# A change to a kernel

A Trainium2 kernel in Tile. Each change is traced through the code before it is run; then its result is given, and at the end why.

## The inputs

From the reference program:

~~~python
D_MODEL = 1024
BATCH = 1
SEQ = 1024
DEPTH = 1
HEAD_DIM = 64
HEADS_PER_GROUP = 8
DILATED_GROUPS = ((128, 1), (512, 4), (2048, 16))
N_GROUPS = len(DILATED_GROUPS)
N_ATTN_HEADS = N_GROUPS * HEADS_PER_GROUP
ATTN_W = N_ATTN_HEADS * HEAD_DIM
ATTN_OUT_W = HEADS_PER_GROUP * HEAD_DIM
BLOCK = 128
REL_BUCKETS = 32
REL_MAX_DISTANCE = 2048
CONV_CHANNELS = D_MODEL
CONV_WIDTH = 31
FFN_HIDDEN = -(-8 * D_MODEL // (3 * 256)) * 256
IN_W = 3 * ATTN_W + 2 * CONV_CHANNELS + 2 * D_MODEL
RMS_EPS = 1e-6
LN_EPS = 1e-5
NEG_INF = -1e30
GRID_W = 64
CTX_LEN = 256
DN_HEADS = 4
DN_HEAD_DIM = 128
DN_WIDTH = DN_HEADS * DN_HEAD_DIM
SHORT_CONV = 5
CHUNK = 64
POOL_GROUPS = 4
POOL_WINDOWS = (2, 4, 8, 16)
POOL_WIDTH = D_MODEL - DN_WIDTH
POOL_GROUP_DIM = POOL_WIDTH // POOL_GROUPS
MIX_WIDTH = DN_WIDTH + POOL_WIDTH
D_FF = 128 * ((8 * D_MODEL // 3 + 127) // 128)
FFN_CONV = 3
N_MOD = 6
NORM_EPS = 1e-6
Q_OFF = 0
K_OFF = DN_WIDTH
V_OFF = 2 * DN_WIDTH
Z_OFF = 3 * DN_WIDTH
def setup_inputs(seed=0):
    out = dict(first_inputs(seed))
    for name, value in second_inputs(seed + 1).items():
        if name != "x":
            out[name + "_2"] = value
    return out
def setup_inputs(seed=0):
    import zlib
    import numpy as np
    out = dict(_drawn_inputs(seed))
    spreads = {}
    factors = {'b_glu': 2.982,
     'b_conv_ln': 3.563,
     'ctx_2': 8.0,
     'c_ctx_2': 8.0,
     'b_mod_2': 3.167,
     'g_pre_mix_2': 5.62,
     'g_post_mix_2': 6.984,
     'g_pre_ffn_2': 4.368,
     'g_post_ffn_2': 6.555,
     'a_log_2': 5.176,
     'o_norm_2': 8.0,
     'pool_scale_2': 7.162}
    for name, (base, spread) in spreads.items():
        noise = np.random.default_rng([zlib.crc32(name.encode()), seed]).standard_normal(out[name].shape)
        drawn = base * np.exp(spread * noise) if base else spread * noise
        out[name] = jnp.asarray(drawn.astype(out[name].dtype))
    for name, factor in factors.items():
        out[name] = (out[name] * factor).astype(out[name].dtype)
    return out
~~~

## The kernel

This version passes the check below. Parts that the changes do not touch are left out, as marked.

~~~python
import math
from types import SimpleNamespace
from contextlib import ExitStack, contextmanager
import numpy as np
import concourse.bass as bass
import concourse.tile as tile
from concourse import mybir
from concourse.masks import make_identity
F32 = mybir.dt.float32
F32R = mybir.dt.float32r
AF = mybir.ActivationFunctionType
ALU = mybir.AluOpType
AX = mybir.AxisListType
PSUM = bass.MemoryType.PSUM
DRAM = bass.MemoryType.DRAM
ADD, SUB, MUL = ALU.add, ALU.subtract, ALU.mult
S = 1024
D = 1024
DIL = (1, 4, 16)
NEG = -1e30
FG = (4, 3, 3, 3, 3, 3, 3)
NYA = 6
BS = 16 * 128 + 16
CH = 8 * BS
NHID = 22
CTX = 256
WINDOWS = (2, 4, 8, 16)
COLS = {}
# ... lines 29 to 37 left out
NCOLS = _n
class Kern:
    def __init__(self, tc, es, I, out, dbg=None):
        self.tc, self.nc, self.I, self.out, self.dbg = tc, tc.nc, I, out, dbg
        p = lambda name, bufs, **kw: es.enter_context(tc.tile_pool(name=name, bufs=bufs, **kw))
        self.const = p("const", 1)
        self.big = p("big", 54)
        self.wr = p("wr", 3)
        self.ws = p("ws", 4)
        self.tmp = p("tmp", 4)
        self.small = p("small", 4)
        self.psm = p("psm", 4, space=PSUM)
        self.dram = p("dram", 1, space=DRAM)
        self.tags = {}
    def a(self, dt=F32, name="a"):
        return self.big.tile([128, 512], dt, tag="a", name=name)
    def t(self, name="t", tag=None, bufs=4):
        if name in self.tags:
            return self.ph.tile([128, 512], F32, tag=name, name=name, bufs=self.tags[name])
        if tag is None:
            return self.tmp.tile([128, 512], F32, tag="t", name=name)
        return self.upool.tile([128, 512], F32, tag=tag, name=name, bufs=bufs)
    @contextmanager
    def phase(self, **tags):
        old = getattr(self, "ph", None), self.tags
        with self.tc.tile_pool(name="ph", bufs=1) as self.ph:
            self.tags = tags
            yield
        self.ph, self.tags = old
    def sm(self, n, name="sm"):
        return self.small.tile([128, n], F32, tag=f"sm{n}", name=name)
    def px(self, name="px", tag="x"):
        return self.psx.tile([128, 512], F32, tag=tag, name=name)
    @contextmanager
    def banks(self, **tags):
        with self.tc.tile_pool(name="psx", bufs=1, space=PSUM) as pool:
            self.psx = SimpleNamespace(tile=lambda shape, dt, tag, name: pool.tile(shape, dt, tag=tag, name=name, bufs=tags[tag]))
            yield
    def pm(self, name="pm"):
        return self.psm.tile([128, 512], F32, tag="m", name=name)
    def col(self, name, i):
        o = COLS[name][0] + i
        return self.cols[:, o:o + 1]
    def free(self, where):
        print("FREE", where, tile.free_sbuf_bytes_per_partition(self.tc))
    @contextmanager
    def later(self, n):
        self.tc.cur_priority += n
        yield
        self.tc.cur_priority -= n
    def dump(self, name, ap):
        if self.dbg is not None and name in self.dbg:
            self.nc.sync.dma_start(self.dbg[name], ap)
    def wload(self, src, nk=4):
        nc = self.nc
        n = nk * 128
        raw = self.wr.tile([128, 512], F32, tag="wr", name="raw")
        hi = self.ws.tile([128, 512], F32R, tag="wh", name="whi")
        lo = self.ws.tile([128, 512], F32R, tag="wl", name="wlo")
        nc.sync.dma_start(raw[:, :n], src)
        nc.scalar.activation(hi[:, :n], raw[:, :n], AF.Copy)
        nc.gpsimd.tensor_tensor(out=lo[:, :n], in0=raw[:, :n], in1=hi[:, :n].bitcast(F32), op=SUB)
        return hi, lo
    def lin(self, src, acts, ns=(0, 1), order=None, ncol=512):
        nc = self.nc
        order = order or list(range(len(acts)))
# ... lines 104 to 116 left out
        return ps
    def split(self, src, eng=None):
        nc = self.nc
        hi, lo = self.a(F32R, "hi"), self.a(F32R, "lo")
        nc.scalar.activation(hi, src, AF.Copy)
        (eng or nc.vector).tensor_tensor(out=lo, in0=src, in1=hi.bitcast(F32), op=SUB)
        return hi, lo
    def addsq(self, acc, src, first):
        nc = self.nc
        if first:
            nc.scalar.activation(acc, src, AF.Square)
        else:
            sq = self.t("sq")
            nc.scalar.activation(sq, src, AF.Square)
            nc.vector.tensor_tensor(out=acc, in0=acc, in1=sq, op=ADD)
# ... lines 132 to 147 left out
    def setup(self):
        nc, c = self.nc, self.const
        self.cols = c.tile([128, NCOLS], F32, name="cols")
        nc.sync.dma_start(self.cols, self.I["cols"])
        self.ident = c.tile([128, 128], F32, name="ident")
        make_identity(nc, self.ident)
        self.ones = c.tile([128, 128], F32, name="ones")
        nc.vector.memset(self.ones, 1.0)
        self.mean = c.tile([128, 128], F32, name="mean")
        nc.vector.memset(self.mean, 1.0 / D)
        self.mhalf = c.tile([128, 16], F32, name="mhalf")
        nc.vector.memset(self.mhalf, -0.5)
        self.hb = c.tile([128, 16], F32, name="hb")
        o = COLS["b_glu"][0]
        nc.vector.tensor_scalar(out=self.hb, in0=self.cols[:, o:o + 16], scalar1=0.5, scalar2=None, op0=MUL)
        self.mod, self.modc = c.tile([128, 48], F32, name="mod"), c.tile([128, 16], F32, name="modc")
        self.gs1, self.gsc, self.gs2, self.gp1, self.gp2 = (c.tile([128, 8], F32, name=n) for n in ("gs1", "gsc", "gs2", "gp1", "gp2"))
        self.hon = c.tile([128, 1], F32, name="hon")
        nc.vector.tensor_scalar(out=self.hon, in0=self.col("o_norm_2", 0), scalar1=0.5, scalar2=None, op0=MUL)
        self.hln = c.tile([128, 8], F32, name="hln")
        o = COLS["b_conv_ln"][0]
        nc.vector.tensor_scalar(out=self.hln, in0=self.cols[:, o:o + 8], scalar1=0.5, scalar2=None, op0=MUL)
    def bias_vectors(self):
        nc = self.nc
        tab = self.small.tile([32, 24], F32, tag="tab", name="tab")
        nc.sync.dma_start(tab, self.I["rel_bias_table"])
        self.vec = []
        for g in range(3):
# ... lines 176 to 183 left out
            d = self.dram.tile([8, 128, 384], F32, name=f"vec{g}")
# ... lines 185 to 187 left out
    def load_in(self):
        nc, I = self.nc, self.I
        self.xn = xn = []
        for n in range(2):
            xn.append([self.a(name="x") for _ in range(8)])
            for k in range(8):
                nc.sync.dma_start(xn[n][k], I["xT"][k, :, n * 512:(n + 1) * 512])
# ... lines 195 to 207 left out
    def glu(self, i):
        nc, I = self.nc, self.I
        up = self.upool.tile([128, 1056], F32, tag="up", name="up")
# ... lines 211 to 221 left out
        with self.later(6000):
            cv = self.upool.tile([128, 1024], F32, tag="cv", name="cv", bufs=1)
# ... lines 224 to 237 left out
    def order(self, g, ps, n, tiles):
        if g == 0:
            return [(ps, tiles[n])]
        dil = DIL[g]
        m = 512 // dil
        v = ps.rearrange("p (m c) -> p c m", c=dil)
        hc = dil // 2
        return [(v[:, ct * hc:(ct + 1) * hc, :],
                 tiles[ct].rearrange("p (c b m) -> p c b m", c=hc, b=2)[:, :, n, :]) for ct in range(2)]
    def proj(self, g, mtile, scale):
        nc = self.nc
        tiles = [self.a(name="qk0"), self.a(name="qk1")]
        for n, p in enumerate(self.lin(self.I["w_in"][mtile], self.h)):
            for s, d in self.order(g, p, n, tiles):
                nc.scalar.activation(d, s, AF.Copy, scale=scale)
        return tiles
# ... lines 254 to 294 left out
    def attn_block(self, g, hh, b, keys, q, k, v, bias):
# ... lines 296 to 299 left out
        st = self.ost.tile([128, 4, 66], F32, tag="st", name="st")
# ... lines 301 to 345 left out
    def zgate(self, m0, m, zd):
        nc = self.nc
        for n, p in enumerate(self.lin(self.I["w_in"][m0 + m], self.h)):
            t = self.t("z")
            nc.scalar.activation(t, p, AF.Tanh, scale=0.5)
            nc.sync.dma_start(zd[m, n], t)
# ... lines 352 to 373 left out
    def merge_heads(self):
        nc = self.nc
        self.oT = [[(self.a(F32R, "oh"), self.a(F32R, "ol")) for _ in range(2)] for _ in range(4)]
        for t in range(8):
            O = self.ost.tile([128, 3, 8, 66], F32, tag="O", name="O", bufs=2)
            for g in range(3):
                nc.sync.dma_start(O[:, g].rearrange("p h d -> p (h d)"), self.od[g][t * 128:(t + 1) * 128, :])
            M, L, E = (self.small.tile([128, 3, 8], F32, tag=f"mg{x}", name="mg") for x in range(3))
# ... lines 382 to 410 left out
    def mixer_out(self):
        nc, I = self.nc, self.I
        p1 = [[None, None] for _ in range(8)]
        for m in range(8):
            for n, p in enumerate(self.lin(I["w_attn_out"][m], self.oT)):
                th = self.t("za")
                nc.sync.dma_start(th, self.zad[m, n])
                p1[m][n] = self.yp.tile([128, 512], F32, tag="y", name="p1")
# ... lines 419 to 454 left out
    def dense_out(self, wname, acts, gpost, xsrc, xdst, finish, order=None):
        nc = self.nc
        for n in range(2):
            acc = self.t("acc")
            ys = []
            for m in range(8):
                p, = self.lin(self.I[wname][m], acts, (n,), order)
                y = self.a(name="y")
                nc.scalar.activation(y, p, AF.Copy)
                self.addsq(acc, p, m == 0)
                ys.append(y)
            self.after(ys, n, acc, gpost, xsrc, xdst, finish)
    def ffn(self, h, win, wout, hidden, gpost, xsrc, xdst, finish, background=None):
        nc, I = self.nc, self.I
# ... lines 469 to 471 left out
        es = ExitStack()
        for gi, gn in enumerate(FG):
# ... lines 474 to 479 left out
            for n in range(2) if last else (None,):
                acc = self.t("acc") if last else None
                for m in range(8):
                    ns = (0, 1) if n is None else (n,)
                    for nn, p in zip(ns, self.lin(I[wout][m, :, i0 * 128:(i0 + gn) * 128], hid, ns)):
                        if gi == 0:
                            ys[m][nn] = self.a(name="y") if 2 * m + nn < NYA else self.yp.tile([128, 512], F32, tag="y", name="y")
# ... lines 487 to 513 left out
    def block1(self):
        nc, I, tc = self.nc, self.I, self.tc
        dt = lambda name, shape: self.dram.tile(shape, F32, name=name)
        self.s0d = dt("s0d", [4, 2, 128, 128])
        self.x1d, self.x2d = dt("x1d", [8, 2, 128, 512]), dt("x2d", [8, 2, 128, 512])
        with ExitStack() as es:
            es.enter_context(self.banks(x=4))
            es.enter_context(self.phase(mo=1, mo2=1))
            self.upool = es.enter_context(tc.tile_pool(name="upool", bufs=2))
            self.ost = es.enter_context(tc.tile_pool(name="ost", bufs=2))
            cs = es.enter_context(tc.tile_pool(name="cs", bufs=1))
            self.csum = [cs.tile([128, 512], F32, name=f"csum{n}") for n in range(2)]
# ... lines 526 to 548 left out
        half = lambda d: (lambda k, n: d[k, n])
        h2, fin = self.norm_to(lambda k: self.col("g_pre_ffn", k))
        with ExitStack() as es:
            es.enter_context(self.banks(x=4))
            es.enter_context(self.phase(acc=3, acc2=2, xr=4, sq=2))
            self.yp = es.enter_context(tc.tile_pool(name="yp", bufs=16))
            self.free("mix")
            mg = self.mixer_out()
            self.dense_out("w_mix_out", mg, lambda k: self.col("g_post_mix", k),
                           lambda k, n: I["xT"][k, :, n * 512:(n + 1) * 512], half(self.x1d), fin)
        with ExitStack() as es:
            es.enter_context(self.banks(x=3, g=1))
            self.yp = es.enter_context(tc.tile_pool(name="yp", bufs=16 - NYA))
            self.gp = es.enter_context(tc.tile_pool(name="gpc", bufs=1))
            self.h3, fin3 = self.norm_to(lambda k: self.gs1[:, k:k + 1], lambda k: self.mod[:, k:k + 1])
            self.ffn(h2, "w_ffn_in", "w_ffn_out", self.swiglu, lambda k: self.col("g_post_ffn", k),
                     half(self.x1d), half(self.x2d), fin3, self.condition())
    def norm_to(self, gain, shift=None):
        nc = self.nc
        h = [[None, None] for _ in range(8)]
        def fin(xs, n, rb):
            for k in range(8):
                x = xs[k]
                nc.vector.scalar_tensor_tensor(out=x, in0=x, scalar=gain(k), in1=rb, op0=MUL, op1=MUL)
                if shift is None:
                    h[k][n] = self.split(x)
                else:
                    h[k][n] = self.split_add(x, shift(k))
        return h, fin
    def split_add(self, x, shift, n=512):
        nc = self.nc
        hi, lo = self.a(F32R, "hi"), self.a(F32R, "lo")
        nc.scalar.activation(hi[:, :n], x[:, :n], AF.Identity, bias=shift, scale=1.0)
        nc.vector.scalar_tensor_tensor(out=lo[:, :n], in0=x[:, :n], scalar=shift, in1=hi[:, :n].bitcast(F32), op0=ADD, op1=SUB)
        return hi, lo
    def condition(self):
        yield
        with self.tc.tile_pool(name="cp", bufs=1) as self.cp:
            yield from self.modulation()
        with self.tc.tile_pool(name="dpc", bufs=1) as self.dp:
            yield from self.context()
    def modulation(self):
        nc, I = self.nc, self.I
        cc = []
        for i in range(2):
            t = self.cp.tile([128, 1024], F32, name=f"c{i}")
            src = I["cc"]
            nc.sync.dma_start(t, bass.AP(tensor=src.tensor, offset=src.offset + i * 1024, ap=[[0, 128], [1, 1024]]))
            th = self.cp.tile([128, 1024], F32, tag="wm", name="th", bufs=2)
            nc.scalar.activation(th, t, AF.Tanh, scale=0.5)
            nc.vector.tensor_scalar(out=th, in0=th, scalar1=0.5, scalar2=0.5, op0=MUL, op1=ADD)
            nc.vector.tensor_tensor(out=t, in0=t, in1=th, op=MUL)
            cc.append(t)
        for j in range(48):
            w = self.cp.tile([128, 1024], F32, tag="wm", name="wm", bufs=2)
            nc.sync.dma_start(w, I["w_mod"][j])
            for i in ((1, 0) if j < 16 else (0,)):
                dst = (self.mod, self.modc)[i]
                junk = w if i == 0 else self.cp.tile([128, 1024], F32, tag="junk", name="junk")
# ... lines 608 to 612 left out
        tt = nc.vector.tensor_tensor
        tt(out=self.mod, in0=self.mod, in1=self.cols[:, o:o + 48], op=ADD)
        tt(out=self.modc, in0=self.modc, in1=self.cols[:, o:o + 16], op=ADD)
        gcol = lambda name: self.cols[:, COLS[name][0]:COLS[name][0] + 8]
        stt = nc.vector.scalar_tensor_tensor
        stt(out=self.gs1, in0=self.mod[:, 8:16], scalar=1.0, in1=gcol("g_pre_mix_2"), op0=ADD, op1=MUL)
# ... lines 619 to 622 left out
    def pool_proj(self):
        nc, I = self.nc, self.I
        for n in range(2):
            for gi in range(4):
                p, = self.lin(I["w_in_2"][17 + gi], self.h3, (n,))
                u = self.t("u")
                nc.scalar.activation(u, p, AF.Copy)
                nc.sync.dma_start(self.pud[gi, n], u)
    def pool_mixer(self, marks):
        nc, I, tc = self.nc, self.I, self.tc
        marks = [marks[i] for i in (4, 5, 6, 7)]
        for gi, w in enumerate(WINDOWS):
            hw, cw = w // 2, 64 + w
            p1 = self.bp.tile([128, 16, 80], F32, tag="p1", name="p1")
            p2 = self.bp.tile([128, 32, 64], F32, tag="p2", name="p2")
            nc.gpsimd.memset(p1[:, :, 0:hw], 0.0)
            nc.gpsimd.memset(p1[:, :, hw + 64:cw], 0.0)
            nc.gpsimd.memset(p2[:, 0:hw, :], 0.0)
            nc.gpsimd.memset(p2[:, hw + 16:w + 16, :], 0.0)
            us = []
            for n in range(2):
                u = self.bp.tile([128, 512], F32, tag="u", name="u", bufs=6)
                nc.sync.dma_start(u, self.pud[gi, n])
                nc.scalar.activation(p1[:, 8 * n:8 * n + 8, hw:hw + 64], u.rearrange("p (r c) -> p r c", c=64), AF.Copy)
                us.append(u)
            eng = nc.vector if gi < 1 else nc.gpsimd
            s, ln = 1, cw
            while s < w:
                ln -= s
                eng.tensor_tensor(out=p1[:, :, 0:ln], in0=p1[:, :, 0:ln], in1=p1[:, :, s:s + ln], op=ADD)
                s *= 2
            ic = self.inv[:, gi, 16:80]
            eng.tensor_tensor(out=p2[:, hw:hw + 16, :], in0=p1[:, :, 0:64],
                              in1=ic[:, None, :].to_broadcast([128, 16, 64]), op=MUL)
            s, ln = 1, 16 + w
            while s < w:
                ln -= s
                eng.tensor_tensor(out=p2[:, 0:ln, :], in0=p2[:, 0:ln, :], in1=p2[:, s:s + ln, :], op=ADD)
                s *= 2
            ir = self.inv[:, gi, 0:16]
            pw = self.bp.tile([128, 128], F32, tag="pw", name="pw")
            nc.sync.dma_start(pw, I["pool_w"][gi])
            ys = []
            v = p2[:, 0:16, :]
            eng.tensor_tensor(out=v, in0=v, in1=ir[:, :, None].to_broadcast([128, 16, 64]), op=MUL)
            for n in range(2):
                u = us[n]
                eng.tensor_tensor(out=u, in0=v[:, 8 * n:8 * n + 8, :].rearrange("p r c -> p (r c)"), in1=u, op=SUB)
                ps = self.px("pw")
                with tc.issue_after(marks[gi][0]), tc.issue_after(marks[gi][1]):
                    nc.tensor.matmul(ps, pw, u, start=True, stop=True)
                    nc.scalar.activation(u, ps, AF.Copy, scale=self.col("pool_scale_2", gi))
                nc.sync.dma_start(self.pod[gi, n], u)
    def dn_consts(self):
        nc, I, pool = self.nc, self.I, self.dp
        self.tri = [pool.tile([128, 128], F32, name=f"tri{d}") for d in range(2)]
        self.dmask = [pool.tile([128, 128], F32, name=f"dmask{d}") for d in range(2)]
        self.mmask = pool.tile([128, 4, 64], F32, name="mmask")
        for d in range(2):
            nc.sync.dma_start(self.tri[d], I["tri"][d])
            nc.sync.dma_start(self.dmask[d], I["dmask"][d])
        nc.sync.dma_start(self.mmask, I["mmask"])
        self.ad = pool.tile([128, 2, 8], F32, name="ad")
        src = I["ad"]
        nc.sync.dma_start(self.ad.rearrange("p a b -> p (a b)"),
                          bass.AP(tensor=src.tensor, offset=src.offset, ap=[[0, 128], [1, 16]]))
        nc.scalar.activation(self.ad[:, 0, :], self.ad[:, 0, :], AF.Exp)
        nc.vector.tensor_scalar(out=self.ad[:, 0, :], in0=self.ad[:, 0, :], scalar1=-1.0, scalar2=None, op0=MUL)
    def dn_dram(self):
        self.ub = [self.dram.tile([16, CH], F32, name=f"ub{i}") for i in range(3)]
        self.bd = [[self.dram.tile([16, CH], F32, name=f"bd{i}{j}") for j in range(2)] for i in range(3)]
    def dn_zero(self, t):
        nc = self.nc
        z = self.t("zero")
        nc.gpsimd.memset(z, 0.0)
        for c in range(4):
            nc.sync.dma_start(t[4 * c:4 * c + 4, :16384].rearrange("u (r c) -> r u c", c=128), z.rearrange("p (u c) -> p u c", u=4))
    @staticmethod
    def diag16(t, u0, n):
        return bass.AP(tensor=t.tensor, offset=t.offset + u0 * CH, ap=[[BS, 8 * n], [128, 16], [1, 16]])
    def gates(self, acts, nch, pool, tag):
        nc, I = self.nc, self.I
        ncol = min(nch * 128, 512)
        for n, p in enumerate(self.lin(I["w_in_2"][16], acts, range(nch * 128 // ncol), None, ncol)):
            gT = self.t("gT")
            nc.scalar.activation(gT[:16, :ncol], p[:16, :ncol], AF.Copy)
            if n == 0:
                ps = self.px("gt")
            for b in range(ncol // 128):
                c = n * ncol // 128 + b
                nc.tensor.transpose(ps[:, c * 16:(c + 1) * 16], gT[:16, b * 128:(b + 1) * 128], self.ident[:16, :16])
        T = lambda name: pool.tile([128, nch, 8], F32, name=name + tag)
        G = pool.tile([128, nch, 16], F32, name="G" + tag)
        nc.vector.tensor_copy(G.rearrange("p c g -> p (c g)"), ps[:, :nch * 16])
        ts, tt, stt = nc.vector.tensor_scalar, nc.vector.tensor_tensor, nc.vector.scalar_tensor_tensor
        beta, x, e, s, s2, pl, g = (T(n) for n in ("beta", "gx", "ge", "gs", "gs2", "gpl", "gg"))
# ... lines 719 to 723 left out
        nc.scalar.activation(e, e, AF.Exp, scale=-1.0)
# ... lines 725 to 742 left out
        for i, (lhs, src) in enumerate(((self.tri, g1), (self.tri, g2), ((self.ones, self.ones), g1), ((self.ones, self.ones), g2))):
# ... lines 744 to 746 left out
        D4 = lambda name: pool.tile([128, 2, nch, 4], F32, name=name + tag)
        f = lambda t: t.rearrange("p d c h -> p (d c h)")
        c1, c2, eg, neg, kd, et, bt = (D4(n) for n in ("c1", "c2", "eg", "neg", "kd", "et", "bt"))
# ... lines 750 to 762 left out
        rows = self.dram.tile([3, 2 * w, 128], F32, name=f"rows{tag}")
# ... lines 764 to 770 left out
        return dict(c1=c1, c2=c2, eg=eg, neg=neg, kd=kd, et=et, bt=bt, rows=rows, nch=nch)
    def row_bcast(self, gt, i, d, h, c0, cn, name):
        r = self.t(name)
        src = gt["rows"]
        nc = self.nc
        off = src.offset + ((i * 2 + d) * gt["nch"] + c0) * 4 * 128 + h * 128
        nc.sync.dma_start(r[:, :cn * 128].rearrange("p (c i) -> p c i", i=128),
                          bass.AP(tensor=src.tensor, offset=off, ap=[[0, 128], [512, cn], [1, 128]]))
        return r
    def qkv(self, mt, acts, ntok):
        nc = self.nc
        cp = self.dp.tile([128, ntok + 4], F32, tag="cpad", name="cpad", bufs=2 if ntok > 512 else 1)
# ... lines 783 to 790 left out
        for n in range(nh):
            y = self.a(name="yT")[:, :ncol]
            b = n * ncol
            nc.vector.tensor_scalar(out=y, in0=cp[:, b:b + ncol], scalar1=self.cols[:, o:o + 1], scalar2=None, op0=MUL)
            for j in range(1, 5):
                nc.vector.scalar_tensor_tensor(out=y, in0=cp[:, b + j:b + j + ncol], scalar=self.cols[:, o + j:o + j + 1],
                                               in1=y, op0=MUL, op1=ADD)
            th = self.dp.tile([128, ncol], F32, tag="th2", name="th", bufs=2)
            nc.scalar.activation(th, y, AF.Tanh, scale=0.5)
            nc.vector.scalar_tensor_tensor(out=y, in0=th, scalar=1.0, in1=y, op0=ADD, op1=MUL)
            out.append(y)
        return out
    def to_tok(self, y, w):
        ps = self.px("tt")
        for b in range(w // 128):
            self.nc.tensor.transpose(ps[:, b * 128:(b + 1) * 128], y[:, b * 128:(b + 1) * 128], self.ident)
        return ps
    def l2(self, y, w, scale):
# ... lines 809 to 812 left out
        junk = self.dp.tile([128, w], F32, tag="th2", name="junk", bufs=2)
        for b in range(nb):
            nc.scalar.activation(junk[:, b * 128:(b + 1) * 128], ps[:, b * 128:(b + 1) * 128], AF.Square, accum_out=ss[:, b:b + 1])
        nc.vector.tensor_scalar(out=ss[:, :nb], in0=ss[:, :nb], scalar1=4e-6, scalar2=None, op0=ADD)
        nc.gpsimd.tensor_tensor(out=r[:, :nb], in0=ss[:, :nb], in1=self.mhalf[:, :nb], op=ALU.pow)
        if scale != 1.0:
            nc.vector.tensor_scalar(out=r[:, :nb], in0=r[:, :nb], scalar1=scale, scalar2=None, op0=MUL)
        tok = self.a(name="tok")
        v = lambda t: t[:, :w].rearrange("p (b d) -> p b d", d=128)
        nc.vector.tensor_tensor(out=v(tok), in0=v(ps), in1=r[:, :nb, None].to_broadcast([128, nb, 128]), op=MUL)
        p2 = self.to_tok(tok, w)
        fT = self.a(name="fT")
        nc.scalar.activation(fT[:, :w], p2[:, :w], AF.Copy)
        return tok, fT
    def head_data(self, h, acts, ntok, with_q):
        nc = self.nc
        w = min(ntok, 512)
        R = dict(kt=[], kT=[], vt=[], qT=[])
# ... lines 831 to 835 left out
        for y in self.qkv(8 + h, acts, ntok):
            ps = self.to_tok(y, w)
            v = self.a(name="vt")
            nc.scalar.activation(v[:, :w], ps[:, :w], AF.Copy, scale=0.5)
            R["vt"].append(v)
        yield
# ... lines 842 to 845 left out
    def dn_prep(self, h, R, gt, with_q, ub, bd):
        nc = self.nc
        nch = gt["nch"]
        cg = min(nch, 4)
        ng = nch // cg
        w = cg * 128
        V = lambda t: t[:, :w].rearrange("p (c i) -> p c i", i=128)
        T4 = lambda tag, bufs: self.dp.tile([128, w], F32, tag=tag, name=tag, bufs=bufs)
        U, A, X, T = ({} for _ in range(4))
        for g in range(ng):
            kT = R["kT"][g]
            kk = self.px("kk")
            for c in range(cg):
                cs = slice(c * 128, (c + 1) * 128)
                nc.tensor.matmul(kk[:, cs], kT[:, cs], kT[:, cs], start=True, stop=True)
            if with_q:
                kq = self.px("kq")
                for c in range(cg):
                    cs = slice(c * 128, (c + 1) * 128)
                    nc.tensor.matmul(kq[:, cs], kT[:, cs], R["qT"][g][:, cs], start=True, stop=True)
            for d in range(2):
                E = self.row_bcast(gt, 0, d, h, g * cg, cg, "E")
                F = self.row_bcast(gt, 1, d, h, g * cg, cg, "F")
                B = self.row_bcast(gt, 2, d, h, g * cg, cg, "B")
                for c in range(cg):
                    cs = slice(c * 128, (c + 1) * 128)
                    nc.vector.scalar_tensor_tensor(out=E[:, cs], in0=E[:, cs], scalar=gt["c1"][:, d, g * cg + c, h:h + 1],
                                                   in1=self.dmask[d], op0=SUB, op1=ADD)
                    nc.vector.scalar_tensor_tensor(out=E[:, cs], in0=F[:, cs], scalar=gt["c2"][:, d, g * cg + c, h:h + 1],
                                                   in1=E[:, cs], op0=SUB, op1=ADD)
                nc.scalar.activation(E[:, :w], E[:, :w], AF.Exp)
                nc.gpsimd.tensor_tensor(out=B[:, :w], in0=B[:, :w], in1=E[:, :w], op=MUL)
                u = T4("U", 6 if ng > 1 else 2)
                nc.vector.tensor_tensor(out=u, in0=kk[:, :w], in1=B[:, :w], op=MUL)
                U[d, g] = u
                u0 = d * nch + g * cg
                nc.sync.dma_start(ub[u0:u0 + cg, :16384].rearrange("u (j i) -> j u i", i=128), V(u))
                if with_q:
                    a = T4("A", 2)
                    nc.vector.tensor_tensor(out=a, in0=kq[:, :w], in1=E[:, :w], op=MUL)
                    nc.sync.dma_start(self.dnd["A"][h, d, g], a)
        sy, Y, N0 = (self.dp.tile([128, 16, 16], F32, tag=n, name=n, bufs=1) for n in ("sy", "Y", "N0"))
        tm = self.dp.tile([128, 15, 15], F32, tag="tm", name="tm", bufs=1)
        m = 8 * nch
        if nch == 8:
            parts, dmas = [slice(0, 128)], [(slice(0, 128), 0, 16)]
        else:
            parts = [slice(64 * d, 64 * d + m) for d in range(2)]
            dmas = [(parts[d], d * nch, nch) for d in range(2)]
        for p, u0, n in dmas:
            nc.sync.dma_start(sy[p], self.diag16(ub, u0, n))
        nc.vector.tensor_scalar(out=N0[0:m], in0=sy[0:m].rearrange("p r c -> p c r"), scalar1=-1.0, scalar2=None, op0=MUL)
        nc.vector.tensor_scalar(out=N0[64:64 + m], in0=sy[64:64 + m], scalar1=-1.0, scalar2=None, op0=MUL)
        for p in parts:
            nc.gpsimd.memset(Y[p], 0.0)
            nc.gpsimd.memset(Y[p].rearrange("p r c -> p (r c)")[:, ::17], 1.0)
        for i in range(1, 16):
            for p in parts:
                n = p.stop - p.start
                nc.vector.tensor_tensor(out=tm[p, 0:i, 0:i], in0=N0[p, i, None, 0:i].to_broadcast([n, i, i]),
                                        in1=Y[p, 0:i, 0:i].rearrange("p j c -> p c j"), op=MUL)
                nc.vector.tensor_reduce(out=Y[p, i, 0:i], in_=tm[p, 0:i, 0:i], op=ADD, axis=AX.X)
        for p in parts:
            nc.vector.tensor_copy(sy[p], Y[p].rearrange("p r c -> p c r"))
        for i, (f, b) in enumerate(((Y, sy), (sy, Y))):
            for d, src in ((0, f), (1, b)):
                nc.sync.dma_start(self.diag16(bd[i], d * nch, nch), src[64 * d:64 * d + m])
        yield
        units = [(d, g) for g in range(ng) for d in range(2)]
        for d, g in units:
            T[d, g], X[d, g] = T4("T", 2 * ng), T4("X", 2 * ng)
            u0 = d * nch + g * cg
            for t, src in ((T[d, g], bd[0]), (X[d, g], bd[1])):
                nc.sync.dma_start(V(t), src[u0:u0 + cg, :16384].rearrange("u (j i) -> j u i", i=128))
        for lv in range(3):
            for d, g in units:
                self.dn_merge(lv, d, cg, U[d, g], T[d, g], X[d, g])
                if lv == 2:
                    bt = gt["bt"][:, d, g * cg:(g + 1) * cg, h]
                    nc.gpsimd.tensor_tensor(out=V(X[d, g]), in0=V(X[d, g]), in1=bt[:, :, None].to_broadcast([128, cg, 128]), op=MUL)
                    if with_q:
                        nc.sync.dma_start(self.dnd["X"][h, d, g], X[d, g])
                yield
        return X
    def dn_merge(self, lv, d, cg, U, T, X):
        nc = self.nc
        w = cg * 128
        bank = self.px("mg", "g")
        G = self.dp.tile([128, w], F32, tag="G", name="G", bufs=4 if cg == 4 else 2)
        if lv == 2:
            a, b = (slice(0, 64), slice(64, 128))[::1 - 2 * d]
            at = lambda c, s: slice(c * 128 + s.start, c * 128 + s.stop)
            for c in range(cg):
                nc.tensor.matmul(bank[b, c * 64:c * 64 + 64], U[a, at(c, b)], T[a, at(c, a)], start=True, stop=True)
            nc.scalar.activation(G[b, :cg * 64], bank[b, :cg * 64], AF.Copy, scale=-1.0)
            for c in range(cg):
                nc.tensor.matmul(bank[a, 256 + c * 64:320 + c * 64], G[b, c * 64:c * 64 + 64], X[b, at(c, b)], start=True, stop=True)
            nc.scalar.activation(X[a, :].rearrange("p (c i) -> p c i", i=128)[:, :, b],
                                 bank[a, 256:256 + cg * 64].rearrange("p (c i) -> p c i", i=64), AF.Copy)
            return
        bs = (16, 32)[lv]
        nq = 64 // bs
        cols = lambda t, odd: t.rearrange("p (q two b) -> p q two b", two=2, b=bs)[:, :, odd, :]
        one = lambda t, c, odd: cols(t[:, c * 128:(c + 1) * 128], odd)
        sel, oth = d, 1 - d
        half = lambda i: bank[:, i * 256:i * 256 + cg * 64].rearrange("p (q b) -> p q b", b=bs)
        for c in range(cg):
            nc.tensor.matmul(half(0)[:, c * nq:(c + 1) * nq], U[:, c * 128:(c + 1) * 128], one(T, c, sel), start=True, stop=True)
        nc.gpsimd.memset(G, 0.0)
        mk = self.mmask[:, 2 * d + lv, :].rearrange("p (q b) -> p q b", b=bs)
        v4 = lambda t: t.rearrange("p (c q) b -> p c q b", c=cg)
        nc.vector.tensor_tensor(out=v4(cols(G, sel)), in0=v4(half(0)), in1=mk[:, None].to_broadcast([128, cg, nq, bs]), op=MUL)
        for c in range(cg):
            nc.tensor.matmul(half(1)[:, c * nq:(c + 1) * nq], G[:, c * 128:(c + 1) * 128], one(X, c, oth), start=True, stop=True)
        nc.vector.tensor_tensor(out=cols(X, oth), in0=cols(X, oth), in1=half(1), op=ADD)
        tp = bank
        for c in range(cg):
            nc.tensor.transpose(tp[:, c * 128:(c + 1) * 128], X[:, c * 128:(c + 1) * 128], self.ident)
        nc.scalar.activation(T, tp[:, :w], AF.Copy)
    def dn_scan(self, h, d, R, gt, X, A, S, out):
        nc = self.nc
        nch = gt["nch"]
        cg = min(nch, 4)
        Q = lambda tag, bufs=4 if out is not None else 2: self.dp.tile([128, 128], F32, tag=tag, name=tag, bufs=bufs)
        for c in (range(nch) if d == 0 else range(nch - 1, -1, -1)):
            g, cs = c // cg, slice((c % cg) * 128, (c % cg) * 128 + 128)
            col = lambda n: gt[n][:, d, c, h:h + 1]
            kdt = Q("kdt")
            nc.scalar.activation(kdt, R["kt"][g][:, cs], AF.Copy, scale=col("kd"))
            pa = self.pm("pa")
            if S is None:
# ... lines 977 to 982 left out
            vn = Q("vn")
            act = nc.scalar.activation(vn, pa[:, 128:256], AF.Copy)
            nc.tensor.matmul(pa[:, 256:384], kdt, vn, start=True, stop=True)
            Sn = Q("S", 16 if out is not None else 3)
# ... lines 987 to 990 left out
            if out is not None:
# ... lines 992 to 998 left out
                else:
                    nc.scalar.activation(o, po[:, 0:128], AF.Copy, scale=col("eg"))
                    seen.add(c)
                nc.vector.tensor_tensor(out=o, in0=o, in1=po[:, 128:256], op=ADD)
                self.last = pe.ins, act.ins
            S = Sn
            yield S
    def scan_both(self, h, R, gt, X, A, S0, out):
        its = [self.dn_scan(h, d, R, gt, X, A, S0[d], out) for d in range(2)]
        S = [None, None]
        for _ in range(gt["nch"]):
            for d in range(2):
                S[d] = next(its[d])
            yield
        return S
    def context(self):
        nc, I = self.nc, self.I
        self.dn_consts()
        acc = self.t("acc")
        def load(k):
            x = self.dp.tile([128, CTX], F32, tag="cx", name="cx", bufs=3)
            nc.sync.dma_start(x, I["ctxT"][k])
            return x
# ... lines 1022 to 1032 left out
        for k in range(8):
            x = load(k)
            nc.vector.scalar_tensor_tensor(out=x, in0=x, scalar=self.gsc[:, k:k + 1], in1=rb[:, :CTX], op0=MUL, op1=MUL)
            hi, lo = (self.dp.tile([128, CTX], F32R, name=f"hc{k}{i}") for i in range(2))
            nc.scalar.activation(hi, x, AF.Identity, bias=self.modc[:, k:k + 1], scale=1.0)
            nc.vector.scalar_tensor_tensor(out=lo, in0=x, scalar=self.modc[:, k:k + 1], in1=hi.bitcast(F32), op0=ADD, op1=SUB)
            hc.append([(hi, lo)])
        yield
        gt = self.gates(hc, 2, self.dp, "c")
        yield
        for h in range(4):
            R = yield from self.head_data(h, hc, CTX, False)
            yield
            X = yield from self.dn_prep(h, R, gt, False, self.ub[0], self.bd[0])
            S = yield from self.scan_both(h, R, gt, X, None, [None, None], None)
# ... lines 1048 to 1050 left out
    def drain(g):
        while True:
            try:
                next(g)
            except StopIteration as e:
                return e.value
    def delta(self):
        nc, I = self.nc, self.I
        gt = self.gtx = self.gates(self.h3, 8, self.gp, "x")
        for h in range(4):
            R = self.drain(self.head_data(h, self.h3, S, True))
            for key in ("kt", "kT", "vt", "qT"):
                for g in range(2):
                    nc.sync.dma_start(self.dnd[key][h, g], R[key][g])
            self.drain(self.dn_prep(h, R, gt, True, self.ub[1 + h % 2], self.bd[1 + h % 2]))
        for h in range(4):
            with self.later(100000):
                for n, p in enumerate(self.lin(I["w_in_2"][12 + h], self.h3)):
                    th = self.t("z")
                    nc.scalar.activation(th, p, AF.Tanh, scale=0.5)
                    nc.vector.scalar_tensor_tensor(out=th, in0=th, scalar=1.0, in1=p, op0=ADD, op1=MUL)
                    nc.sync.dma_start(self.szd[h, n], th)
    def states(self):
        nc = self.nc
        sc, ots = [], []
        def load(src):
            t = self.a(name="dn")
            nc.sync.dma_start(t, src)
            return t
        for h in range(4):
            S0 = []
            for d in range(2):
                S0.append(self.dp.tile([128, 128], F32, tag="S", name="S0", bufs=16))
                nc.sync.dma_start(S0[d], self.s0d[h, d])
            R = {key: [load(self.dnd[key][h, g]) for g in range(2)] for key in ("kT", "vt", "kt", "qT")}
            X, A = {}, {}
            for d, g in ((0, 0), (1, 1)):
                X[d, g], A[d, g] = load(self.dnd["X"][h, d, g]), load(self.dnd["A"][h, d, g])
            ot = [self.dp.tile([128, 512], F32, tag="o", name="o", bufs=8) for _ in range(2)]
            ots.append(ot)
            sc.append((h, R, X, A, S0, ot))
        its = []
        for h, R, X, A, S0, ot in sc:
            for d, g in ((0, 1), (1, 0)):
                X[d, g], A[d, g] = load(self.dnd["X"][h, d, g]), load(self.dnd["A"][h, d, g])
            its.append(self.scan_both(h, R, self.gtx, X, A, S0, (ot, set())))
        marks = []
        for _ in range(8):
            for it in its:
                next(it)
            marks.append(self.last)
        self.pool_mixer(marks)
        return ots
    def mix_acts(self, ots):
        nc = self.nc
        acts = [[None, None] for _ in range(8)]
# ... lines 1107 to 1111 left out
        for n in range(2):
            for h in range(4):
# ... lines 1114 to 1118 left out
                nc.vector.tensor_scalar(out=ss, in0=ss, scalar1=1.0 / 128, scalar2=1e-6, op0=MUL, op1=ADD)
                nc.gpsimd.tensor_tensor(out=r, in0=ss, in1=self.mhalf[:, :4], op=ALU.pow)
                v = o.rearrange("p (b d) -> p b d", d=128)
                nc.gpsimd.tensor_tensor(out=v, in0=v, in1=r[:, :, None].to_broadcast([128, 4, 128]), op=MUL)
                z = self.t("z")
                nc.sync.dma_start(z, self.szd[h, n])
# ... lines 1125 to 1128 left out
    def convglu(self, idx, w, h, first, step):
# ... lines 1130 to 1132 left out
        for ns in ((0,), (1,)) if first else ((0, 1),):
            for i in idx:
                if i not in gps:
                    gps[i] = self.fp.tile([128, 1028], F32, tag="gp", name="gp")
                    nc.gpsimd.memset(gps[i][:, 0:1], 0.0)
                    nc.gpsimd.memset(gps[i][:, 1025:1026], 0.0)
                for n, pg in zip(ns, self.lin(w[i], h, ns)):
                    nc.scalar.activation(gps[i][:, 1 + n * 512:1 + (n + 1) * 512], pg, AF.Copy)
                if 1 not in ns:
                    continue
                a = []
                o = COLS["conv_ffn_2"][0] + 3 * i
                for n in range(2):
                    b = n * 512
                    s = self.t("sg")
                    nc.vector.tensor_scalar(out=s, in0=gps[i][:, b:b + 512], scalar1=self.cols[:, o:o + 1], scalar2=None, op0=MUL)
                    for j in range(1, 3):
                        nc.vector.scalar_tensor_tensor(out=s, in0=gps[i][:, b + j:b + j + 512], scalar=self.cols[:, o + j:o + j + 1],
                                                       in1=s, op0=MUL, op1=ADD)
                    th = self.t("th")
                    nc.scalar.activation(th, s, AF.Tanh, scale=0.5)
                    nc.vector.scalar_tensor_tensor(out=s, in0=th, scalar=1.0, in1=s, op0=ADD, op1=MUL)
                    a.append(s)
# ... lines 1156 to 1159 left out
    def block2(self):
        nc, I, tc = self.nc, self.I, self.tc
        dt = lambda name, shape: self.dram.tile(shape, F32, name=name)
        self.x3d = dt("x3d", [8, 2, 128, 512])
        self.pod, self.szd = (dt(n, [4, 2, 128, 512]) for n in ("pod", "szd"))
        half = lambda d: (lambda k, n: d[k, n])
        self.pud = dt("pud", [4, 2, 128, 512])
        self.dnd = {key: dt("dnd" + key, [4, 2, 128, 512]) for key in ("kt", "kT", "vt", "qT")}
        for key in ("X", "A"):
            self.dnd[key] = dt("dnd" + key, [4, 2, 2, 128, 512])
        with ExitStack() as es0:
            self.gp = es0.enter_context(tc.tile_pool(name="gp", bufs=1))
            with ExitStack() as es:
                es.enter_context(self.banks(x=2, g=2))
                self.dp = es.enter_context(tc.tile_pool(name="dp", bufs=1))
                self.dn_consts()
                self.pool_proj()
                self.delta()
                self.free("delta")
            es = ExitStack()
            es.enter_context(self.banks(x=4))
            self.dp = es.enter_context(tc.tile_pool(name="dps", bufs=1))
            self.bp = es.enter_context(tc.tile_pool(name="bp", bufs=1))
            self.inv = self.bp.tile([128, 4, 80], F32, name="inv")
            src = I["inv"]
            nc.sync.dma_start(self.inv.rearrange("p a b -> p (a b)"),
                              bass.AP(tensor=src.tensor, offset=src.offset, ap=[[0, 128], [1, 320]]))
            acts = self.mix_acts(self.states())
            self.free("states")
            es.close()
        with ExitStack() as es:
            es.enter_context(self.banks(x=4))
            es.enter_context(self.phase(acc=2, acc2=2, xr=4, sq=2))
            self.yp = es.enter_context(tc.tile_pool(name="yp", bufs=16 - NYA))
            self.fp = es.enter_context(tc.tile_pool(name="fp", bufs=4))
            h4, fin = self.norm_to(lambda k: self.gs2[:, k:k + 1], lambda k: self.mod[:, 24 + k:25 + k])
            self.dense_out("w_out_2", acts, lambda k: self.gp1[:, k:k + 1], half(self.x2d), half(self.x3d), fin,
                           [4, 5, 6, 7, 0, 1, 2, 3])
            self.free("ffn2")
            self.ffn(h4, "w_up_2", "w_down_2", self.convglu, lambda k: self.gp2[:, k:k + 1], half(self.x3d),
                     (lambda k, n: self.out[k, :, n * 512:(n + 1) * 512]), None)
def body(tc, nc, I, out, dbg=None):
    with ExitStack() as es:
        K = Kern(tc, es, I, out, dbg)
        K.setup()
        K.block1()
        K.block2()
def _bucket(dist):
    d = np.maximum(dist, 0)
    df = np.maximum(d, 1).astype(np.float32)
    large = 16 + (np.log(df / np.float32(16)) / np.float32(math.log(2048 / 16)) * np.float32(16)).astype(np.int32)
    return np.where(d < 16, d, np.minimum(large, 31))
def _wt(w):
    k, m = w.shape
    return np.ascontiguousarray(w.reshape(k // 128, 128, m // 128, 128).transpose(2, 1, 0, 3).reshape(m // 128, 128, k))
def _vec(v):
    v = v.reshape(-1, v.shape[-1])
    return v.reshape(v.shape[0], -1, 128).transpose(2, 1, 0).reshape(128, -1)
def layout(inputs):
    X = {k: np.asarray(v) for k, v in inputs.items()}
    A = {}
    A["xT"] = np.ascontiguousarray(X["x"][0].T).reshape(8, 128, 1024)
    for n in ("w_in", "w_conv_out", "w_attn_out", "w_mix_out", "w_ffn_in", "w_ffn_out"):
        A[n] = _wt(X[n][0])
    A["cols"] = np.ascontiguousarray(np.concatenate([_vec(X[n][0]) for n in COLS], axis=1))
    A["rel_bias_table"] = X["rel_bias_table"]
    oh = np.zeros((3, 32, 384), np.float32)
    mv = np.full((3, 8, 384), NEG, np.float32)
    for g, dil in enumerate(DIL):
        for j in range(384):
            off = 255 - j
# ... lines 1231 to 1248 left out
    for d in range(2):
        for lv, bs in enumerate((16, 32)):
            c = np.arange(64)
            blk = (c // bs) * 2 + d
            want = blk + 1 if d == 0 else blk - 1
            mm[:, 2 * d + lv, :] = -(np.arange(128)[:, None] // bs == want[None, :]).astype(np.float32)
# ... lines 1255 to 1264 left out
def kernel(**inputs):
# ... lines 1266 to 1269 left out
    I = {k: nc.dram_tensor("in_" + k, v.shape, mybir.dt.from_np(v.dtype), kind="ExternalInput").ap()
         for k, v in arrays.items()}
    out = nc.dram_tensor("out_x", (8, 128, 1024), F32, kind="ExternalOutput").ap()
# ... lines 1273 to 1278 left out
~~~

## The check

Each version is built for the chip and then run in the instruction-level simulator with its race detector on. The run must end, and the outputs must be finite and agree with the reference within bounds. A version can fail by a data race, a semaphore race, a deadlock, NaN or inf, wrong values, a read of memory that it has not written, or a refusal by the build. The simulator fills memory that was never written with NaN and refuses most reads of bytes that still belong to an earlier tile. Tile gives a tile its slot at its first write; tiles of one tag take their slots in the order in which the code first writes them, while other ready work may be reordered; a deadlock over slots is found when the kernel is built. The race detector takes semaphore waits and drains, with what follows from them, as order. Queue order serves between TensorE's matmuls and transposes, except in the row-tile case below; on another engine it does not order a compute instruction's write after an earlier compute instruction's read, whatever the distance. It also counts as data races, when nothing orders them, two engines on one PSUM bank and 32-partition quadrant, reads included; two matmuls from different row tiles of one tiling mode into one bank and quadrant; and two Pool instructions in which different Q7 cores both read or both write the same 16 partitions, the cores being counted from each operand's start partition. A wait on an engine's compute instruction covers its earlier compute instructions. Most reads of SBUF or PSUM bytes last written under another tensor's name are refused, padding included.

## Change 1, to the kernel above

~~~diff
--- before.py
+++ after.py
@@ -630,7 +630,7 @@
                 nc.sync.dma_start(self.pud[gi, n], u)
     def pool_mixer(self, marks):
         nc, I, tc = self.nc, self.I, self.tc
-        marks = [marks[i] for i in (4, 5, 6, 7)]
+        marks = [marks[i] for i in (5, 7, 8, 9)]
         for gi, w in enumerate(WINDOWS):
             hw, cw = w // 2, 64 + w
             p1 = self.bp.tile([128, 16, 80], F32, tag="p1", name="p1")
@@ -866,7 +866,6 @@
             for d in range(2):
                 E = self.row_bcast(gt, 0, d, h, g * cg, cg, "E")
                 F = self.row_bcast(gt, 1, d, h, g * cg, cg, "F")
-                B = self.row_bcast(gt, 2, d, h, g * cg, cg, "B")
                 for c in range(cg):
                     cs = slice(c * 128, (c + 1) * 128)
                     nc.vector.scalar_tensor_tensor(out=E[:, cs], in0=E[:, cs], scalar=gt["c1"][:, d, g * cg + c, h:h + 1],
@@ -874,9 +873,8 @@
                     nc.vector.scalar_tensor_tensor(out=E[:, cs], in0=F[:, cs], scalar=gt["c2"][:, d, g * cg + c, h:h + 1],
                                                    in1=E[:, cs], op0=SUB, op1=ADD)
                 nc.scalar.activation(E[:, :w], E[:, :w], AF.Exp)
-                nc.gpsimd.tensor_tensor(out=B[:, :w], in0=B[:, :w], in1=E[:, :w], op=MUL)
                 u = T4("U", 6 if ng > 1 else 2)
-                nc.vector.tensor_tensor(out=u, in0=kk[:, :w], in1=B[:, :w], op=MUL)
+                nc.vector.tensor_tensor(out=u, in0=kk[:, :w], in1=E[:, :w], op=MUL)
                 U[d, g] = u
                 u0 = d * nch + g * cg
                 nc.sync.dma_start(ub[u0:u0 + cg, :16384].rearrange("u (j i) -> j u i", i=128), V(u))
@@ -892,10 +890,16 @@
         else:
             parts = [slice(64 * d, 64 * d + m) for d in range(2)]
             dmas = [(parts[d], d * nch, nch) for d in range(2)]
+        be = self.dp.tile([128, 16], F32, tag="be", name="be", bufs=2)
+        rows = gt["rows"]
         for p, u0, n in dmas:
             nc.sync.dma_start(sy[p], self.diag16(ub, u0, n))
-        nc.vector.tensor_scalar(out=N0[0:m], in0=sy[0:m].rearrange("p r c -> p c r"), scalar1=-1.0, scalar2=None, op0=MUL)
-        nc.vector.tensor_scalar(out=N0[64:64 + m], in0=sy[64:64 + m], scalar1=-1.0, scalar2=None, op0=MUL)
+            nc.sync.dma_start(be[p], bass.AP(tensor=rows.tensor, offset=rows.offset + (4 * nch + u0) * 512 + h * 128,
+                                             ap=[[512, n], [16, 8], [1, 16]]))
+        for d in range(2):
+            p = slice(64 * d, 64 * d + m)
+            src, b = (sy[p].rearrange("p r c -> p c r"), be[p, :, None]) if d == 0 else (sy[p], be[p, None, :])
+            nc.vector.scalar_tensor_tensor(out=N0[p], in0=src, scalar=-1.0, in1=b.to_broadcast([m, 16, 16]), op0=MUL, op1=MUL)
         for p in parts:
             nc.gpsimd.memset(Y[p], 0.0)
             nc.gpsimd.memset(Y[p].rearrange("p r c -> p (r c)")[:, ::17], 1.0)
@@ -913,13 +917,13 @@
         yield
         units = [(d, g) for g in range(ng) for d in range(2)]
         for d, g in units:
-            T[d, g], X[d, g] = T4("T", 2 * ng), T4("X", 2 * ng)
+            T[d, g], X[d, g] = self.a(name="T")[:, :w], T4("X", 2 * ng)
             u0 = d * nch + g * cg
             for t, src in ((T[d, g], bd[0]), (X[d, g], bd[1])):
                 nc.sync.dma_start(V(t), src[u0:u0 + cg, :16384].rearrange("u (j i) -> j u i", i=128))
         for lv in range(3):
             for d, g in units:
-                self.dn_merge(lv, d, cg, U[d, g], T[d, g], X[d, g])
+                self.dn_merge(lv, d, cg, U[d, g], T[d, g], X[d, g], lambda c: gt["bt"][:, d, g * cg + c, h:h + 1])
                 if lv == 2:
                     bt = gt["bt"][:, d, g * cg:(g + 1) * cg, h]
                     nc.gpsimd.tensor_tensor(out=V(X[d, g]), in0=V(X[d, g]), in1=bt[:, :, None].to_broadcast([128, cg, 128]), op=MUL)
@@ -927,17 +931,19 @@
                         nc.sync.dma_start(self.dnd["X"][h, d, g], X[d, g])
                 yield
         return X
-    def dn_merge(self, lv, d, cg, U, T, X):
+    def dn_merge(self, lv, d, cg, U, T, X, beta):
         nc = self.nc
         w = cg * 128
         bank = self.px("mg", "g")
-        G = self.dp.tile([128, w], F32, tag="G", name="G", bufs=4 if cg == 4 else 2)
+        G = self.dp.tile([128, w], F32, tag="G", name="G", bufs=3 if cg == 4 else 2)
         if lv == 2:
             a, b = (slice(0, 64), slice(64, 128))[::1 - 2 * d]
             at = lambda c, s: slice(c * 128 + s.start, c * 128 + s.stop)
             for c in range(cg):
                 nc.tensor.matmul(bank[b, c * 64:c * 64 + 64], U[a, at(c, b)], T[a, at(c, a)], start=True, stop=True)
-            nc.scalar.activation(G[b, :cg * 64], bank[b, :cg * 64], AF.Copy, scale=-1.0)
+            for c in range(cg):
+                nc.vector.tensor_scalar(out=G[b, c * 64:c * 64 + 64], in0=bank[b, c * 64:c * 64 + 64], scalar1=beta(c)[b],
+                                        scalar2=-1.0, op0=MUL, op1=MUL)
             for c in range(cg):
                 nc.tensor.matmul(bank[a, 256 + c * 64:320 + c * 64], G[b, c * 64:c * 64 + 64], X[b, at(c, b)], start=True, stop=True)
             nc.scalar.activation(X[a, :].rearrange("p (c i) -> p c i", i=128)[:, :, b],
@@ -953,8 +959,8 @@
             nc.tensor.matmul(half(0)[:, c * nq:(c + 1) * nq], U[:, c * 128:(c + 1) * 128], one(T, c, sel), start=True, stop=True)
         nc.gpsimd.memset(G, 0.0)
         mk = self.mmask[:, 2 * d + lv, :].rearrange("p (q b) -> p q b", b=bs)
-        v4 = lambda t: t.rearrange("p (c q) b -> p c q b", c=cg)
-        nc.vector.tensor_tensor(out=v4(cols(G, sel)), in0=v4(half(0)), in1=mk[:, None].to_broadcast([128, cg, nq, bs]), op=MUL)
+        for c in range(cg):
+            nc.vector.scalar_tensor_tensor(out=one(G, c, sel), in0=half(0)[:, c * nq:(c + 1) * nq], scalar=beta(c), in1=mk, op0=MUL, op1=MUL)
         for c in range(cg):
             nc.tensor.matmul(half(1)[:, c * nq:(c + 1) * nq], G[:, c * 128:(c + 1) * 128], one(X, c, oth), start=True, stop=True)
         nc.vector.tensor_tensor(out=cols(X, oth), in0=cols(X, oth), in1=half(1), op=ADD)
@@ -1095,9 +1101,10 @@
                 X[d, g], A[d, g] = load(self.dnd["X"][h, d, g]), load(self.dnd["A"][h, d, g])
             its.append(self.scan_both(h, R, self.gtx, X, A, S0, (ot, set())))
         marks = []
-        for _ in range(8):
-            for it in its:
-                next(it)
+        for i in range(10):
+            for j, it in enumerate(its):
+                if j == 3 and i > 1 or j < 3 and i < 8:
+                    next(it)
             marks.append(self.last)
         self.pool_mixer(marks)
         return ots
@@ -1171,6 +1178,7 @@
             self.gp = es0.enter_context(tc.tile_pool(name="gp", bufs=1))
             with ExitStack() as es:
                 es.enter_context(self.banks(x=2, g=2))
+                es.enter_context(self.phase(E=3, F=2))
                 self.dp = es.enter_context(tc.tile_pool(name="dp", bufs=1))
                 self.dn_consts()
                 self.pool_proj()
~~~

### Trace

1. Hunks in order.
- a. `pool_mixer` takes marks (5, 7, 8, 9).
- b. `dn_prep` drops the `B` broadcast and the Pool multiply; `u = kk * E`.
- c. New tile `be` [128,16], tag "be", filled by DMA from `rows`; `N0` built by `scalar_tensor_tensor`.
- d. `T` moves to `self.a`, tag "a", 54 slots.
- e. `dn_merge` gets `beta`; tag "G" goes from 4 to 3 slots; at lv 2 the PSUM evacuation moves from ScalarE to VectorE.
- f. lv 0/1: one `scalar_tensor_tensor` per chunk.
- g. `states` runs 10 trips, head 3 two trips late.
- h. `phase(E=3, F=2)` wraps the delta section.

2. Hunk c, address. `row_bcast` reads `((i*2+d)*nch + c0)*512 + h*128`, chunk step 512; with i=2 that is `(4*nch + d*nch + c0)*512 + h*128`. The new offset `(4*nch + u0)*512 + h*128` with u0 = d*nch agrees. For nch=8: u0=0, n=16, 16×8 = 128 partitions, last element (32+15)*512 + 384 + 127 = 24575; `rows` holds 3×2×8×512 = 24576. For nch=2: n=2, 16 partitions, last (8+3)*512 + 511 = 6143 of 6144. These are the bytes the `B` load read, under the same tensor. Partition 8u+b gets beta of tokens 16b..16b+15, the order of `diag16`. In bounds.

3. Hunk c, value. The old U[j,i] was kk·E·beta[i], since `B` is broadcast over partitions and varies along columns. `sy[p,r,c]` = U[j=r, i=c]. For d=0, N0[a,b] = −sy[b,a], column index a, factor `be[p,:,None]`: right. For d=1, N0[r,c] = −sy[r,c]·be[c], factor `be[p,None,:]`: right. Both inputs start at partition 64d, and for nch=2 only partitions 0:16 and 64:80 are written and read. Patterns have two free dimensions; the scalar is an immediate.

4. Hunks e, f, value. The matmul gives out[i,n] = Σ_j U[j,i]·T[j,n], so beta[i] becomes a per-partition factor of the output. `gt["bt"][:, d, chunk, h]` is indexed by token on partitions, as its use on X shows. Whether `bt` equals plane 2 of `rows` is set in left-out lines of `gates`. The lambda is called inside the same trip, so d and g are current. At lv 2 `beta(c)[b]` starts on the partitions of `bank[b]` and `G[b]`; the sign −1 is kept. At lv 0/1 out, in0 and `mk` are all [128,nq,bs]; only in0 is in PSUM, which meets the Trainium skill, "PSUM — Partial Sum Buffer": at most one tensor input from PSUM for VectorE.

5. Hunk e, bank. At lv 2 VectorE reads `bank[b, c*64:...]` four times, then TensorE writes `bank[a, 256+...]` from row tile b, while the first matmuls came from row tile a into partitions b. The quadrants differ, and second-group matmul c reads G chunk c, written after the bank reads. ScalarE then reads quadrants a after the last matmul. Could second-group c=0 overlap the VectorE read for c=1? Even if it did, it would be on other quadrants, so no conflict is counted. `G` with 3 slots: each G is written and consumed inside one `dn_merge`, so release needs no later G.

6. Hunk d. Does tag "a" run out? In `delta`, `h3` holds 8×2×2 = 32 slots until the last `lin`. R holds 8; T adds 4: 44. R's kt, vt leave by DMA, kT and qT after the kk/kq matmuls. The next head's `head_data` waits for slots, but T of head h is written earlier in code order and is released by merges that need no later "a" tile. In `context`, T adds 2 while the block 1 FFN holds h2 (32), 6 `ys`, hidden pairs up to 8 (46), plus R. With_q is false and ntok 256: kt, kT, vt, 3 tiles: 49, plus T: 51 of 54. The last-group phase, with `fin3` writing 32 tiles, is in left-out lines of `ffn` and `after`, as is the pace at which the background generator is stepped. The number of yields is unchanged. On the printed lines the count fits, with little margin. `[:, :w]` slices only written columns.

7. Hunk h. `self.t("E")` and `"F"` now come from pool "ph": 5×2 KiB = 10 KiB. Per g, E for d=0,1 and F each finish within their d trip; 3 and 2 slots suffice. Space in this section: tag "T" gone −8 KiB, G −2 KiB, `be` about +128 B or its padding. Net growth is about zero. In `context`, tags are empty, E and F stay on "t" with 4 slots, now with one fewer user; "T" 2×1 KiB is freed. The pools close in stack order.

8. Hunk g, counts. Precedence gives (j==3 and i>1) or (j<3 and i<8). Heads 0–2 step at i=0..7, head 3 at i=2..9: 8 calls each, matching the 8 yields of `scan_both`. `marks` has 10 entries; index 9 exists. `self.last` is set in trip 0 by head 2 provided the `out is not None` branch sets it each step, as printed. At i=8, 9 it is head 3's. Marks only add issue order.

9. Hunk g, slots. Tag "S" has 16 slots: 8 S0 are written first. Each step writes one Sn and frees the previous S. At most 8 live plus new ones; head 3's S0 pair is held two trips longer. Trip 0: 6 new (14). Trip 1: the 15th and 16th take free slots, the rest take the S0 slots of heads 0–2, freed in trip 0. No cycle. Tag "a" in `states`: 48 first loads, then 8 more, 56 against 54. The last two, X and A of head 3 for (1,0), need releases. The first releases come when heads 0–2 finish a group: X[0,0], A[0,0] after trip 3. Head 3 needs X[1,0] only at chunk 3 of d=1, its fifth step, trip 6. In the passing order it was trip 4. The delay adds slack. "kdt", "vn" and "m" are per-step tiles.

10. Removed items. The `B` DMA and the Pool multiply are gone with their waits, the multiply's on `E` after Exp included; `u` now depends directly on `E` after Exp and on `kk`. The hand-built pattern on `rows` uses the same tensor handle as `row_bcast`, so its dependency on the writer is tracked the same way; E and F use this form. VectorE neighbours `N0` writes then reads are data dependencies on tiles.

11. Weighing. No certain fault was found. Beta moves consistently to the diagonal blocks and all three merge levels. The riskiest new items are `T` on tag "a" during the block 1 FFN, counted at 51 of 54 in step 6 with part of `ffn` left out, and the space balance of step 7, closed by the removal of `T4("T", 2 * ng)` and `bufs=3`. A failure, if any, would be a slot deadlock or a build refusal. The forecast is a pass.

Verdict before the run: it passes the check (chance of passing: 72 in 100).

### Result

The version deadlocked.

~~~text
DeadlockException: Deadlock detected!
Tile kdt_13446 (needed by I-13447, InstActivation from kernel.py::980) is waiting for a slot of tag 'kdt' (without tag= or offset=, a tile's tag is its name) of pool 'dpc' (bufs=2); all of that tag's slots are held by kdt_13400, kdt_13409.
Tile cpad_13679 (needed by I-13680, InstMemset from kernel.py::783) is waiting for a slot of tag 'cpad' (without tag= or offset=, a tile's tag is its name) of pool 'dpc' (bufs=1); all of that tag's slots are held by cpad_13540.
Tile G_13284 (needed by I-13287, InstMemset from kernel.py::960) is waiting for a slot of tag 'G' (without tag= or offset=, a tile's tag is its name) of pool 'dpc' (bufs=2); all of that tag's slots are held by G_13202, G_13243.
Tile Y_14760 (needed by I-14770, InstMemset from kernel.py::904) is waiting for a slot of tag 'Y' (without tag= or offset=, a tile's tag is its name) of pool 'dpc' (bufs=1); all of that tag's slots are held by Y_13902.
Tile T_13156 (needed by I-13158, InstDMACopy from kernel.py::923) is waiting for a slot of tag 'a' of pool 'big' (bufs=54); all of that tag's slots are held by T_13152, fT_12747, hi_10035, hi_10040, hi_10045, hi_10050, hi_10055, hi_10060, hi_10065, hi_10070, hi_12579, hi_12584, hi_12812, hi_12817, hi_13007, hi_13012, hi_9569, hi_9574, hi_9579, hi_9584, hi_9589, hi_9594, hi_9599, hi_9604, lo_10036, lo_10041, lo_10046, lo_10051, lo_10056, lo_10061, lo_10066, lo_10071, lo_12580, lo_12585, lo_12813, lo_12818, lo_13008, lo_13013, lo_9570, lo_9575, lo_9580, lo_9585, lo_9590, lo_9595, lo_9600, lo_960 [cut]
Tile whi_13563 (needed by I-13566, InstActivation from kernel.py::98) is waiting for a slot of tag 'wh' of pool 'ws' (bufs=4); all of that tag's slots are held by whi_13421, whi_13473, whi_13503, whi_13545.
Tile raw_13683 (needed by I-13686, InstDMACopy from kernel.py::97) is waiting for a slot of tag 'wr' of pool 'wr' (bufs=3); all of that tag's slots are held by raw_13562, raw_13609, raw_13639.
[cut]
~~~

## Trying a fix

`T_13156`, a tile of tag 'a', finds all 54 slots of 'big' held, one by its partner `T_13152`. `dn_prep` now takes both from `self.a`, and `context` runs it beside the first FFN. The cut list opens with 16 `hi` tiles numbered 9569 to 10070 and six numbered 12579 to 13012. With their `lo` partners that is 32 for `h2` and 12 for the hidden group. Likely six `y` (`NYA`) and `kt`, `kT`, `vt` bring it to 53: one place is free, two are needed. The merges wait for `T`, so 'G' and 'kdt' of 'dpc' stay held; scans and `lin` likely share banks, which stalls the release of the hidden tiles. Step 6 counted 51. A repair can take `context`'s `T` off tag 'a'; `delta` can keep it there, where its space pays for `E` and `F`.

~~~diff
--- before.py
+++ after.py
@@ -918,5 +918,6 @@
         units = [(d, g) for g in range(ng) for d in range(2)]
         for d, g in units:
-            T[d, g], X[d, g] = self.a(name="T")[:, :w], T4("X", 2 * ng)
+            T[d, g] = self.a(name="T")[:, :w] if with_q else T4("T", 2 * ng)
+            X[d, g] = T4("X", 2 * ng)
             u0 = d * nch + g * cg
             for t, src in ((T[d, g], bd[0]), (X[d, g], bd[1])):
~~~

In `context` the pool 'dpc' again has two `T` slots of 1 KiB, and tag 'a' sees the demand of the passing version. In `delta` 32 tiles of `h3`, 8 of `R` and 4 `T` make 44 of 54. The new risk is space: 'dpc' is now larger than in the passing version by the two small `be` tiles. A fault in `states` or a wrong value of `bt` may still be hidden, but the counts there close, so a pass is likelier. Chance of passing: 77 in 100.

The patched version passed the check.

The run confirms that keeping `T` off tag "a" in `context` cures the fault, and that the space for `be` suffices; the patched version was not run on a chip. It leaves unproven the `y`, `kt` and `vt` shares, which the cut list does not show, and the shared banks, a guess at left-out lines. The list opens with "T_13152, fT_12747", not with `hi` tiles. Only `context`'s move of `T` is given up; no hunk was tested alone.

## Why change 1 failed

The rule that decides the case: the tiles of one tag are first written in code order, so a full tag clears only if a holder can be released without the waiting tile. Here `banks(x=3, g=1)` gives "g" one slot, and the level-1 merge of d=0 comes after the level-0 merge of d=1, which needs its own `T`. Why the hidden tiles of the FFN are not released either is inferred, since the body of `lin` and parts of `ffn` are left out. Before the change `T4("T", 2 * ng)` gave `T` its own tag with a slot for each unit.

On a chip. The build stops while the instructions are being ordered, so no program exists and nothing reaches a chip.

The trace in hindsight. Step 6 visited the right place and miscounted: "hidden pairs up to 8 (46)". Eight pairs are 16 tiles, but 8 were added. The printed call `self.lin(I[wout][m, :, i0 * 128:(i0 + gn) * 128], hid, ns)` likely takes activations of the form `h[k][n] = self.split(x)`, which gives gn × 2 × 2 tiles: 12 for gn = 3. The sum is then 32 + 6 + 12 + 3 + 2 = 55, not 51. For `context` the step also never asked whether the first `T` could be released without the second. Step 11 rested the pass on "51 of 54".

Step 9 also miscounts: "48 first loads, then 8 more, 56 against 54". The second loop loads 4 tiles per head, 16 in all, so the total is 64 and ten loads wait, not only "the last two". The patched version keeps those lines and passes.

To carry over. When a tile moves from its own tag onto a shared tag, count the live tiles of that tag at every call site, including a generator interleaved with another phase, with each hi/lo pair as two tiles per half. If the count exceeds `bufs`, check whether any holder can be released without the waiting tile.
